# A change to a kernel

A Trainium2 kernel in raw Bass. Each change is traced through the code before it is run; then its result is given, and at the end why.

## The inputs

From the reference program:

~~~python
D_MODEL = 1024
BATCH = 1
SEQ = 256
DEPTH = 1
HEAD_DIM = 64
N_SWA_HEADS = 8
N_SWA_KV = 2
WINDOW = 128
BLOCK = 128
N_DSA_HEADS = 4
N_IDX_HEADS = 4
IDX_DIM = 64
TOPK_MAX = 256
N_MEM_HEADS = 4
MEM_LEN = 256
N_BRANCH = 3
D_FF = 4 * D_MODEL
ROPE_THETA = 10000.0
EPS = 1e-6
SWA_WIDTH = N_SWA_HEADS * HEAD_DIM
SWA_KV_WIDTH = N_SWA_KV * HEAD_DIM
DSA_WIDTH = N_DSA_HEADS * HEAD_DIM
MEM_WIDTH = N_MEM_HEADS * HEAD_DIM
IN_SPLITS = (SWA_WIDTH, SWA_KV_WIDTH, SWA_KV_WIDTH,
             DSA_WIDTH, HEAD_DIM, HEAD_DIM,
             N_IDX_HEADS * IDX_DIM, IDX_DIM, N_IDX_HEADS,
             MEM_WIDTH, N_BRANCH * D_MODEL)
D_IN = sum(IN_SPLITS)
DEPTH_2 = 2
N_A_LAYERS = DEPTH_2 // 2
N_B_LAYERS = DEPTH_2 - N_A_LAYERS
DN_ALPHA = (2.0 * DEPTH_2) ** 0.25
DN_BETA = (8.0 * DEPTH_2) ** -0.25
LN_EPS = 1e-5
FFN_DIM = int(math.ceil(8 * D_MODEL / 3 / 256)) * 256
SGU_HIDDEN = 4 * D_MODEL
SGU_HALF = SGU_HIDDEN // 2
SGU_GROUPS = 8
SGU_CHUNK = 128
N_HEADS = 16
def setup_inputs(seed=0):
    out = dict(first_inputs(seed))
    for name, value in second_inputs(seed + 1).items():
        if name != "x":
            out[name + "_2"] = value
    return out
def setup_inputs(seed=0):
    import zlib
    import numpy as np
    out = dict(_drawn_inputs(seed))
    spreads = {}
    factors = {'g_mix': 3.291,
     'b_gate': 8.0,
     'sinks': 23.624,
     'g_mem': 8.0,
     'g_mlp': 3.131,
     'g_final': 2.758,
     'rel_table_2': 4.062,
     'sgu_ln_g_2': 8.0,
     'sgu_ln_b_2': 51.02,
     'sgu_b_s_2': 4.737,
     'cmp_b1_2': 22.891}
    for name, (base, spread) in spreads.items():
        noise = np.random.default_rng([zlib.crc32(name.encode()), seed]).standard_normal(out[name].shape)
        drawn = base * np.exp(spread * noise) if base else spread * noise
        out[name] = jnp.asarray(drawn.astype(out[name].dtype))
    for name, factor in factors.items():
        out[name] = (out[name] * factor).astype(out[name].dtype)
    return out
~~~

## The kernel

This version passes the check below. Parts that the changes do not touch are left out, as marked.

~~~python
from contextlib import ExitStack
import numpy as np
import concourse.bass as bass
from concourse import mybir
F32 = mybir.dt.float32
I32 = mybir.dt.int32
BF16 = mybir.dt.bfloat16
F32R = mybir.dt.float32r
ACT = mybir.ActivationFunctionType
ALU = mybir.AluOpType
AX = mybir.AxisListType
P = 128
S = 256
NB = S // P
D = 1024
KT = D // P
HD = 64
# ... lines 18 to 48 left out
NH, NG = 16, 4
N_CMP = S // 16 - 1
CMP_KEYS = [sum(16 * n + 31 <= (b + 1) * P - 1 for n in range(N_CMP)) for b in range(NB)]
N_REL = 2 * P + P - 1
N_FFN = 4
MLP_BODY, FFN_BODY = 3, 2
V_BG, N_VEC = 0, 3
V_B1, V_PE, N_COLV = KT * N_VEC, KT * N_VEC + 4, KT * N_VEC + 4 + 32
# ... lines 57 to 96 left out
def plan_tiles():
# ... lines 98 to 102 left out
    def shared_norm(n, tiles):
        return half_norm(n, 0) + [("n", n, 1, 0), tiles[0], ("n", n, 1, 1), tiles[1]]
    def ffn(f):
        first = [("f", f, 0, t) for t in range(2)]
        rest = [(kind, f, c, t) for c in range(1, FFN_CHUNKS) for kind in ("a1", "a3") for t in range(2)]
        if f in TOK:
            return shared_norm(TOK[f], first) + rest[0:2] + [("ht", f)] + rest[2:]
        return first + rest
    def mix(steps):
        out = []
        for s in steps:
            if s[0] == "G":
                out += [("g", 2 * s[1] + s[2])]
            elif s[0] == "T":
                out += [("T", s[1], p) for p in range(4)]
        return out
    names += norm(0) + [("p", g, b) for g in range(2) for b in range(NB)]
    names += half_norm(1, 0) + [("p", 2, 0)] + half_norm(1, 1) + [("p", 2, 1), ("vec",)]
    names += [("p", 3, b) for b in range(NB)]
    names += [("mk", f) for f in range(2)] + [("mv", b) for b in range(NB)]
    names += [("g", 0)] + [("turn", i) for i in range(-(-N_TURN // 2))] + [("g", 1)]
    names += mix(MIX1)
    names += [("mw", j) for j in range(KT // 2)] + [("mg", ft) for ft in range(KT)]
    names += shared_norm(2, [("m", 0), ("m", 1)])
    names += [("ma", 2, 0), ("hm", 0), ("hm", 1), ("rel",), ("ma", 2, 1)]
    names += [("ma", c, f) for c in range(3, MLP_CHUNKS) for f in range(2)]
    names += ffn(0) + [("wst", i) for i in range(2)]
    names += shared_norm(4, [("sv", 0, b) for b in range(NB)])
    names += [("sv", g, b) for g in range(1, 4) for b in range(NB)]
    names += [("su", i) for i in range(15)] + [("mix", i) for i in range(2)] + [("su", 15)]
    names += [("mix", i) for i in range(2, 16)]
    names += ffn(1)
    names += shared_norm(6, [("kv", b) for b in range(NB)])
    names += [("kT", s, f) for s in (0, 1, 2, 4) for f in range(2)]
    third = ffn(2)
    names += [("cr", 0)] + [("ch", 0, m) for m in range(2)] + third[0:2]
    names += [("cr", 1)] + third[2:4] + [("ch", 1, m) for m in range(2)] + third[4:]
    names += [("n", 7, 0, 0), ("ck",), ("n", 7, 0, 1), ("n", 7, 1, 0), ("cv",), ("n", 7, 1, 1)]
    def probs(i):
        return [("pt", i, p) for p in range(4)]
    names += [("qg",)] + [("q", i) for i in range(4)] + [("q", 4), ("qt",), ("q", 5), ("cs", 0)] + probs(0)
    names += [("q", 6), ("ct", 0), ("ov", 0), ("q", 7), ("cs", 1)]
    for i in range(1, N_PAIR):
        names += probs(i) + [("ov", i)]
        if i == 2:
            names += [("ct", 1)]
    names += ffn(3) + norm(9)
    held, out, turn = [0] * 8, {}, 0
    begun = {}
    for seq, name in enumerate(names):
        if name[0] == "n" and name[1] in (3, 4, 5, 6, 8) and name[2:] == (0, 0):
            f = {n: f for f, n in TOK.items()}.get(name[1])
            tiles = {4: ("sv", 0), 6: ("kv",)}.get(name[1], ("f", f, 0))
            for tile in (name, tiles + (0,), ("n", name[1], 0, 1), tiles + (1,)):
                begun[tile], turn = turn % 4, turn + 1
        if name in SHARED_ACC:
            bank = SHARED_ACC[name]
        elif name in begun:
            bank = begun[name]
        elif name[0] == "m":
            bank = 3 * name[1]
        elif name[0] == "ma":
            bank = (2 * name[1] + name[2]) % MLP_BODY
        elif name[0:3] == ("n", 1, 1):
            bank = 6 + name[3]
        elif name[0:2] == ("p", 0):
            bank = 6 + name[2]
        elif name[0:2] == ("n", 2):
            bank = 2 + name[3]
        elif name[0] == "hm":
            bank = 3 * name[1]
        elif name[0] == "rel":
            bank = 6
        elif name[0] == "vec":
            bank = 5
        elif name == ("cr", 1):
            bank = 4
        elif name[0:2] == ("ch", 1):
# ... lines 181 to 254 left out
    at = 4 * n + 2 * b + h
    return at if at else 1
def rows_made(n, b, h):
    at = sum(3 if m in SHARED else 4 for m in range(n)) + 2 * b + h + 1
# ... lines 259 to 263 left out
def both(n, half):
    return (half, half + 2) if n < 2 else (2 * half, 2 * half + 1)
# ... lines 266 to 277 left out
def two_blocks(nc, t, out):
    ctx = ExitStack()
    with ctx:
        def sb(name, shape, dt=F32):
            return ctx.enter_context(nc.sbuf_tensor(name, shape, dt))
        def place(offset):
# ... lines 284 to 293 left out
        place(128)
# ... lines 295 to 302 left out
        place(128)
        with nc.sbuf_tensor("shared_rows", [P, 3 * MLP_BODY * 512], F32) as shared_rows:
            pass
        hid = sb("hid", [P, MLP_BODY, 512])
        hid_hi = sb("hid_hi", [P, MLP_BODY, 2, S], F32R)
        hid_lo = sb("hid_lo", [P, MLP_BODY, 2, S], F32R)
        hid_tok = hid[:, 2, :].rearrange("p (b c) -> p b c", b=NB)
        place(128)
# ... lines 311 to 316 left out
        place(192)
        split = sb("split", [P, SPLIT, 2, UNIT + SPARE], F32R)
        place(128)
# ... lines 320 to 322 left out
        colv = sb("colv", [P, N_COLV])
# ... lines 324 to 350 left out
        def take(at, *shape, of=None):
            n = int(np.prod(shape))
            a = (arena if of is None else of)[:, at[0]:at[0] + n]
            at[0] += n
            if len(shape) == 1:
                return a
            names = "abcd"[:len(shape)]
            return a.rearrange("p (%s) -> p %s" % (" ".join(names), " ".join(names)),
                               **{x: s for x, s in zip(names[:-1], shape[:-1])})
# ... lines 360 to 363 left out
        at = [0]
        memt = take(at, NB, D, of=shared_rows)
        vec_rows = take(at, D, of=shared_rows)[0:N_VEC]
        pe_rows = take(at, P, of=shared_rows)[0:32]
        b1_rows = take(at, P, of=shared_rows)[0:4]
        g_mix_rows = take(at, D, of=shared_rows)
        roped = take([0], NB, R_COLS, of=shared_rows)
        rel = [xn_flat.rearrange("p (h s) -> p h s", s=S), take([0], NH // 2, S, of=shared_rows)]
        at = [NH // 2 * S]
        pc = take(at, NB, NH, 32, of=shared_rows)
        pcT = take(at, NG, S, of=shared_rows)
        at = [2 * KT * S]
        rel_rows = take(at, NH)[0:33]
        onehot = take(at, N_REL)[0:33]
        rel_out = take(at, N_REL)
        rel_wide = take(at, P)[0:33]
        at = [2 * KT * S]
        proj = take(at, NB, C_GATE)
        qkT = take(at, N_TURN, S)
        rope_tmp = qkT[:].rearrange("p a s -> p (a s)")[:, 0:4 * NB * 10 * 32].rearrange(
            "p (x b h e) -> p x b h e", x=4, b=NB, h=10)
        gate_rest = take(at, 6, S)
        kmT = take(at, 2, S)
        vm = take(at, NB, S)
        isc = take(at, NB, S)
        maskD = take(at, NB, S)
        def gate_tile(i):
            return gate_rest[:, i, :] if i < 6 else shared_rows[:, (i - 6) * S:(i - 5) * S]
        both_hT = (hT_hi, hT_lo)
        both_two = (two[:, 0], two[:, 1])
        at = [0]
        uT = take(at, 16, S)
        vtok = take(at, NB, SGU)
        ws = vtok[:, 0, 0:GROUPS * P].rearrange("p (g s) -> p g s", g=GROUPS)
        wsT = take(at, GROUPS, P)
        sgu_g = take(at, SGU)
        sgu_b = take(at, SGU)
        bs_bc = take(at, GROUPS * P)
        at = [0]
        qT = take(at, 8, S)
        prob_late = take(at, 8, S)
        k_cmp = take(at, 2, 2, 2, S)
        k_att = take(at, 2, 2, 2, S)
        vv = take(at, 2 * NB, NG, HD)
        cx_all = take(at, 2 * 16 * NG * 16)
# ... lines 409 to 415 stand in the diff
        sc = take(at, 2, NB, 8, 16)
        cw2 = take(at, 2, 2, HD)
        nsa_g = take(at, NB, 3 * NH)
        nsa_gT = take(at, S)[0:3 * NH, :]
        rel_dram = nc.dram_tensor("rel_scratch", (NH, P, N_REL), F32, kind="Internal")
        ident = const[:, K_ID:K_ID + P]
        mask_swa = const[:, K_SWA:K_SWA + S]
        mask_causal = const[:, K_CAUSAL:K_CAUSAL + S]
        freq = const[:, K_FREQ:K_FREQ + 32]
        row_valid = const[:, K_ROW:K_ROW + 1]
        arrived = [sem(f"arrived{i}") for i in range(SLOTS)]
        half_done = sem("half_done")
        unit_used = sem("unit_used")
        hi_ready = sem("hi_ready")
        split_ready = sem("split_ready")
        hT_rounded = sem("hT_rounded")
        first_in, first_hi, first_lo = ([sem(f"first_{what}{u}") for u in range(2)] for what in ("in", "hi", "lo"))
        g_mix_in, g_mix_ready, g_mem_in = sem("g_mix_in"), sem("g_mix_ready"), sem("g_mem_in")
        g_mix_zeroed, ident_made = sem("g_mix_zeroed"), sem("ident_made")
        turned_by_dve = sem("turned_by_dve")
        tile_done = sem("tile_done")
        tile_read = [sem(f"tile_read{i}") for i in range(8)]
        x_in = [[sem("x_in00"), sem("x_in01")], [sem("x_in1")]]
        mem_in, ident_in, const_in, vec_in, rel_in, sink_ld, pos_in = (
            sem(n) for n in ("mem_in", "ident_in", "const_in", "vec_in", "rel_in", "sink_ld", "pos_in"))
        fills = sem("fills")
        gb_in = sem("gb_in")
        sgu_in = sem("sgu_in")
        cw2_in = sem("cw2_in")
        cmp_in, cmp_used = [sem(f"cmp_in{h}") for h in range(2)], sem("cmp_used")
        rel_wide_ready, rel_stored, rel_back = (
            sem("rel_wide_ready"), sem("rel_stored"), [sem(f"rel_back{i}") for i in range(2)])
        cols_ready = sem("cols_ready")
# ... lines 449 to 485 left out
        def frees(name):
            return tile_read[TILES[name][0]]
# ... lines 488 to 495 left out
        def halves(q, n):
            place = split_slot(q)
            if place == EXTRA:
                return [r.rearrange("p k s -> p (k s)")[:, 0:n] for r in both_two]
            if place == IN_ARENA:
                return [old_rows[:, part, 0:n] for part in range(2)]
            at = split_shift(q)
            return [split[:, place, part, at:at + n] for part in range(2)]
# ... lines 504 to 514 left out
        def attention(n):
            tiles = []
            if n < 2:
                for h in range(8):
# ... lines 519 to 521 left out
                    tiles.append((qkT[part, T_QS + j, n * P:(n + 1) * P], qkT[part, T_KS, 0:w], w,
                                  mask_swa[:, S - w:S], 0.125, sinks[:, h:h + 1],
                                  [proj[:, k, C_VS + kv * HD:C_VS + (kv + 1) * HD] for k in range(n + 1)],
                                  64 * (h % 2), (h // 2) * P))
            else:
                for b in range(NB):
                    for h in (0, 2, 1, 3):
# ... lines 529 to 531 left out
                        if n == 2:
                            tiles.append((qkT[part, T_QM + h // 2, qs], kmT[part, h // 2, :], S, zeros[:, :], 0.125,
                                          GONE, [vm[:, k, h * HD:(h + 1) * HD] for k in range(NB)], *o))
                        else:
                            w = P * (b + 1)
                            tiles.append((qkT[part, T_QD + h // 2, qs], qkT[part, T_KD, 0:w], w, maskD[:, b, 0:w],
                                          0.125, GONE,
                                          [proj[:, k, C_VD:C_VD + HD] for k in range(b + 1)], *o))
# ... lines 540 to 561 left out
        def _(sp):
# ... lines 563 to 567 left out
            def wide(w, c0, half, n=2 * UC):
                return up(w, c0, n)[:, half * 4:half * 4 + 4, :]
# ... lines 570 to 603 left out
            def load(name):
# ... lines 605 to 613 left out
                if from_two_places(name):
                    pair, half = wide_pair(name)
                    for j, (w, c0) in enumerate(pair):
                        sp.dma_start(ring[:, u % SLOTS, :].rearrange("p (k c) -> p k c", k=4)[:, :, j * UC:(j + 1) * UC],
                                     wide(w, c0, half, UC)).then_inc(arrived[u % SLOTS], 16)
# ... lines 619 to 718 left out
        def _(pe):
            owed = [0]
            def mm(o, lhsT, rhs, start, stop):
                ins = pe.matmul(o, lhsT, rhs, start=start, stop=stop)
                return ins
# ... lines 724 to 742 left out
            def up_T_split(o, unit, c0, n, norm=None, act=both_hT):
                for k in range(KT):
                    if norm is not None:
                        normed(norm, NB - 1, k)
                    for w, a, start, stop in passes(k, KT - 1):
                        ins = mm(o, unit[w][:, k, c0:c0 + n], two_streams(act[a][:, k, :]), start, stop)
# ... lines 749 to 751 left out
            def up_T_parts(o, unit, c0):
                for k in range(KT):
                    ins = mm(o[:, :], unit[0][:, k, c0:c0 + P],
# ... lines 755 to 757 left out
                for k in range(KT):
                    ins = mm(o[:, 0:S], unit[1][:, k, c0:c0 + P], two_streams(hT_hi[:, k, :]), False, k == KT - 1)
                return ins
            def up_tok_split(o, unit, n, b, act=both_hT):
                for k in range(KT):
                    for w, a, start, stop in passes(k, KT - 1):
                        ins = mm(o, act[a][:, k, b * P:(b + 1) * P], two_streams(unit[w][:, k, 0:n]), start,
# ... lines 765 to 768 left out
            def branch(o, unit, k0, ks, cols, at):
                for k in range(ks):
                    for w, a, start, stop in passes(k, ks - 1):
                        ins = mm(o, unit[w][:, k0 + k, cols], two_streams(both_two[a][:, at + k, :]), start,
# ... lines 773 to 775 left out
            def down_half(unit, act, b, opens=False):
                for k in range(2):
                    for w, a, start, _ in passes(k, 1):
                        for h in range(2):
                            ins = mm(acc[b * 2 + h][:, :], act(a, k)[:, b * P:(b + 1) * P],
# ... lines 781 to 787 left out
            def down_last(before, last, n):
                units = [before]
                def add(u, b, h, ks=range(2)):
                    unit, act = units[u]
                    for k in ks:
                        for w, a, _, stop in passes(k, 1):
                            ins = mm(acc[b * 2 + h][:, :], act(a, k)[:, b * P:(b + 1) * P],
# ... lines 795 to 808 left out
                if n in SHARED:
                    unit, act = units[1]
                    for j, (k, w, a) in enumerate((k, w, a) for k in range(2) for w, a in ((0, 0), (0, 1), (1, 0))):
                        if j == 2:
                            turn_rows(n, 0, 0)
                        ins = mm(acc[3][:, :], act(a, k)[:, P:2 * P], two_streams(unit[w][:, k, 512:1024]), False, j == 5)
# ... lines 815 to 821 left out
            def wide_products(o, name, half, b, w, a, ks=range(4), stop=False):
                unit = parts(name, 4)
                for k in ks:
                    start = (half, k, w, a) == (0, 0, 0, 0)
                    ins = mm(o[:, :], both_hT[a][:, 4 * half + k, b * P:(b + 1) * P], two_streams(unit[w][:, k, :]),
# ... lines 827 to 893 left out
            def keep_warm(n):
                nil = zeros[:, :].bitcast(BF16)
                for _ in range(n):
                    settle(mm(acc[2][:, :], nil[:, 0:P], nil[:, 0:512], True, True))
# ... lines 898 to 900 left out
            def spread_gain():
# ... lines 902 to 904 left out
                for h in range(2):
                    settle(mm(acc[h][:, :], one_row[used], g_mix_rows[used, h * 512:(h + 1) * 512], True, True
# ... lines 907 to 971 left out
            place = open_tile(("vec",))
            for k in range(KT):
                settle(turn(place[:, k * N_VEC:(k + 1) * N_VEC], vec_rows[:, k * P:(k + 1) * P], N_VEC))
            turn(place[:, V_B1:V_B1 + 4], b1_rows, 4)
            turn(place[:, V_PE:V_PE + 32], pe_rows, 32).then_inc(tile_done, 1)
            have(("proj", WIDE_PROJ))
            for b in range(NB):
                n = C_GATE - WIDE_PROJ * UC
                place = open_tile(("p", 3, b))
                up_tok_split(place[:, 0:n], parts(("proj", WIDE_PROJ), KT), n, b).then_inc(tile_done, 1)
# ... lines 982 to 1018 left out
            def index_scores(half):
                tiles = [open_pair(("I", 2 * half + a)) for a in range(2)]
                for b in range(NB):
                    w = P * (b + 1)
                    for a in range(2):
                        part = slice(64 * a, 64 * a + 64)
                        ins = mm(tiles[a][:, b * S:b * S + w], qkT[part, T_QI + half, b * P:(b + 1) * P],
# ... lines 1026 to 1030 left out
            def score_pairs(n, half):
                tiles = attention(n)
                pairs = both(n, half)
                o = [open_pair((n, p)) for p in pairs]
                for a in range(2):
                    for p, bank in zip(pairs, o):
                        q, k, w = tiles[2 * p + a][:3]
                        ins = mm(bank[:, a * S:a * S + w], q, k, True, True)
# ... lines 1039 to 1055 left out
            def values(n, pairs):
# ... lines 1057 to 1065 left out
                for p, a, k in order:
                    _, _, w, _, _, _, v, part, col = tiles[2 * p + a]
                    last = k == w // P - 1
                    ins = mm(o_bank[part:part + 64, col:col + P], v[k], probT[:, (4 * n + p) % 4, a, k, :], k == 0, last)
# ... lines 1070 to 1074 left out
            def batch(step):
# ... lines 1076 to 1082 left out
                else:
                    for half in range(2):
                        values(n, both(n, half))
# ... lines 1086 to 1117 left out
            def mlp(n):
                def turn_hidden(c):
# ... lines 1120 to 1122 left out
                    for ft in range(2):
                        for b in range(NB):
                            ins = turn(o[:, ft * S + b * P:ft * S + (b + 1) * P],
                                       hid[:, c, b * S + ft * P:b * S + (ft + 1) * P])
# ... lines 1127 to 1160 left out
                mm(o[:, 0:N_REL], rel_wide, onehot, True, True).then_inc(tile_done, 1)
# ... lines 1162 to 1178 left out
            def ffn(f, between=None):
# ... lines 1180 to 1216 left out
                def chunk(c):
# ... lines 1218 to 1225 left out
                    if c == 0 and f not in TOK:
                        for m in range(2):
                            tile_copied(pe, ("ch", 1, m))
# ... lines 1229 to 1274 left out
            def mix(ft):
                g = ft // 2
                o = open_tile(("mix", ft))
                for b in range(NB):
                    ins = mm(o[:, b * P:(b + 1) * P], vtok[:, b, ft * P:(ft + 1) * P], wsT[:, g, :], True, True)
# ... lines 1280 to 1309 left out
                for f in range(2):
                    up_T_split(tiles[f][:, 0:S], parts(("kv", s), KT), f * P, P).then_inc(tile_done, 1)
                owed[0] += 1
            def compress(s):
                o = open_tile(("cr", s))
                pe.wait_ge(cx_ready, s + 1)
                for h in range(2):
                    pe.wait_ge(cmp_in[h], 16 * (s + 1))
                    for j in range(8):
                        part = slice(64 * (j % 2), 64 * (j % 2) + 64)
                        ins = mm(o[part, 0:S], cx[:, s, 8 * h + j].rearrange("p g i -> p (g i)"), cmp_w[h][:, j, :],
                                 h == 0 and j < 2, h == 1 and j >= 6)
                        if j < 7:
                            settle(ins)
                    ins.then_inc(tile_done if h else cmp_used, 1)
            def turn_compressed(s):
                tile_copied(pe, ("cr", s))
                for m in range(2):
                    o = open_tile(("ch", s, m))
                    for half in range(2):
                        ins = mm(o[:, 0:HD], hid_tok[:, s, m * P:(m + 1) * P], ident[:, 64 * half:64 * half + 64],
                                 half == 0, half == 1)
                    ins.then_inc(tile_done, 1)
            compress(0)
            def compression(step):
                if step == 1:
                    compress(1)
                else:
                    turn_compressed(step // 2)
            ffn(2, compression)
            pe.wait_ge(cw2_in, 32)
            for m in range(2):
                tile_copied(pe, ("ch", 0, m))
            o = open_tile(("ck",))
# ... lines 1344 to 1367 stand in the diff
            firsts = {}
            def first_queries(j, passes, h):
                _, unit, n = places[j]
                for w, a in passes:
                    for k in range(4 * h, 4 * h + 4):
                        ins = mm(firsts[j][0:n, 0:S], unit[w][:, k, 0:n], two_streams(both_hT[a][:, k, :]),
                                 (w, a, k) == (0, 0, 0), (w, a, k) == (0, 1, KT - 1))
                        if (w, a, k) == (0, 0, 0):
                            settle(ins)
                return ins
            for j in range(2):
                firsts[j] = open_tile(places[j][0])
            by_high, by_low = ((0, 0), (1, 0)), ((0, 1),)
            for b in range(NB):
                pe.wait_ge(hT_rounded, rounded_rows(7, b, 0))
            first_queries(0, by_high, 0)
            first_queries(1, by_high[0:1], 0)
            turn_rows(7, 1, 1)
            first_queries(1, by_high[1:2], 0)
            for b in range(NB):
                tile_copied(pe, ("n", 7, b, 0))
            for j in range(2):
                first_queries(j, by_low, 0)
            for b in range(NB):
                pe.wait_ge(hT_rounded, rounded_rows(7, b, 1))
            for j in range(2):
                first_queries(j, by_high, 1)
            for b in range(NB):
                tile_copied(pe, ("n", 7, b, 1))
            first_queries(0, by_low, 1).then_inc(tile_done, 1)
            owed[0] += 1
            first_queries(1, by_low, 1).then_inc(tile_done, 1)
            def queries(i):
                have(("q", i // 2))
# ... lines 1402 to 1411 left out
            def pair_scores(i, b):
                if b == 0:
                    tile_copied(pe, ("q", i))
                for br in range(2):
                    for hh in range(2):
# ... lines 1417 to 1420 left out
                        ins = mm(pair_bank(i, p)[:, br * S:br * S + w], qT[part, i, b * P:(b + 1) * P],
# ... lines 1422 to 1426 left out
            def compressed_scores(c):
# ... lines 1428 to 1430 left out
                for b in range(NB):
                    for i in range(4):
                        ins = mm(o[:, b * P + i * 32:b * P + (i + 1) * 32], qT[:, 4 * c + i, b * P:(b + 1) * P],
# ... lines 1434 to 1455 left out
            def pair_values(i):
# ... lines 1457 to 1462 left out
                for hh in range(2):
                    r = (2 * i + hh) % 4
                    settle(mm(heads[hh], vc[:, g, r * HD:(r + 1) * HD], pcT[:, g, :], True, False))
                for br in range(2):
                    for hh in range(2):
                        mm(heads[hh][:, P:S], vv[:, br * NB + 1, g, :], probT[:, 2 + hh, br, 1, :], False, False)
                for br in range(2):
                    for hh in range(2):
                        ins = mm(heads[hh], vv[:, br * NB, g, :], probT[:, hh:4:2, br, 0, :], False, br == 1)
# ... lines 1472 to 1478 left out
            for name in (("kT", 2, 1), ("kT", 4, 1), ("kv", 1), ("ck",), ("cv",)):
# ... lines 1480 to 1526 left out
        def _(act):
# ... lines 1528 to 1544 left out
            def deviation(n, b):
                act.wait_ge(var_ready, NB * n + b + 1)
                src = msq[:, b:b + 1] if n < 4 else mv[:, b, 1:2]
                act.activation(sd[:, b:b + 1], src, ACT.Sqrt,
                               bias=eps[:, 0:1] if n < 4 else eps[:, 1:2]).then_inc(sd_ready, 1)
# ... lines 1550 to 1557 left out
            def scale_second_half(n):
# ... lines 1559 to 1566 left out
                act.activation(dst, src, ACT.Identity, bias=shift[:, 0:1], scale=rstd[:, 0:1]).then_inc(rows_scaled, 1)
# ... lines 1568 to 1581 left out
            def copy_tile(name, dst, cols=S):
                o = tile_ready(act, name)
                act.activation(dst, o[:, 0:cols], ACT.Copy).then_inc(frees(name), 1)
            def copy_streams(name, dst, cols=S, scale=1.0):
                o = tile_ready(act, name)
                act.activation(in_order(dst), from_streams(o[:, 0:cols]), ACT.Copy, scale=scale).then_inc(frees(name), 1)
# ... lines 1588 to 1645 left out
            def gate(i, f):
# ... lines 1647 to 1649 left out
                act.activation(in_order(gate_tile(f)), from_streams(o[:, 0:S]), ACT.Tanh, scale=0.5,
                               bias=colv[:, row:row + 1]).then_inc(frees(("g", f)), 1)
# ... lines 1652 to 1658 left out
            def exps(n):
# ... lines 1660 to 1663 left out
                for k, tile in enumerate(attention(n)):
# ... lines 1665 to 1667 left out
                    ins = act.activation(s, s, ACT.Exp, bias=neg_max[:, m, k:k + 1], accum_out=row_sum[:, m, k:k + 1])
# ... lines 1669 to 1677 left out
            def copy_probs(n):
                tiles = attention(n)
                for p in range(4):
# ... lines 1681 to 1686 left out
                    act.activation(dst, src, ACT.Copy).then_inc(frees(("T", n, p)), 1)
# ... lines 1688 to 1813 left out
            def gelu_v(g, b):
                o = tile_ready(act, ("sv", g, b))
                act.activation(in_order(vtok[:, b, g * 2 * UC:(g + 1) * 2 * UC]), from_streams(o[:, :]),
                               ACT.Gelu).then_inc(frees(("sv", g, b)), 1)
            shared_norm(4, mixer[2], ACT.Gelu, lambda: gelu_v(0, 0))
# ... lines 1819 to 1826 left out
            for i in range(8):
                for f in range(2):
                    o = tile_ready(act, ("su", 2 * i + f))
                    act.activation(in_order(uT[:, 2 * i + f, :]), from_streams(o[:, 0:S]), ACT.Gelu).then_inc(frees(("su", 2 * i + f)), 1)
                round_unit(mixer[i + 11])
                if i == 1:
                    for b in range(NB):
                        act.wait_ge(sgu_var, b + 1)
                        act.activation(sd[:, b:b + 1], mv[:, b, 1:2], ACT.Sqrt, bias=eps[:, 1:2]).then_inc(sgu_sd, 1)
            for i in range(3, 7):
                round_unit(("so", i))
            round_unit(("w1", 1, 0))
            round_unit(("so", 7))
            round_unit(("w3", 1, 0))
            shared_norm(5, ("w1", 1, 1), ACT.Silu)
            ffn(1, (("kv", 3), ("kv", 5)))
            def copy_values(b):
                o = tile_ready(act, ("kv", b))
                rows = vv.rearrange("p (t b) g d -> p t b (g d)", t=2)[:, :, b, :]
                act.activation(rows, from_streams(o[:, :]), ACT.Copy).then_inc(frees(("kv", b)), 1)
            shared_norm(6, ("kv", 0), None, lambda: copy_values(0))
            round_unit(("kv", 1))
            copy_values(1)
            round_unit(("kv", 2))
            key_slot = {0: 0, 1: 1, 2: 2, 4: 3}
            for s in KV_ORDER[2:]:
                for f in range(2):
                    copy_streams(("kT", s, f), keys(key_slot[s], 0)[:, f, :])
                tile_copied(act, ("kT", s, 1))
                for half in range(2):
                    act.dma_start(keys(key_slot[s], 1)[64 * (1 - half):64 * (1 - half) + 64],
                                  keys(key_slot[s], 0)[64 * half:64 * half + 64]).then_inc(k_swapped[key_slot[s]], 16)
                if s == 0:
                    round_unit(("kv", 4))
                if s == 2:
                    round_unit(("w1", 2, 0))
            act.wait_ge(fills, 4)
# ... lines 1864 to 1872 stand in the diff
            copy_raw(0)
            round_unit(("w3", 2, 0))
            def compression(step):
                if step == 1:
                    copy_raw(1)
                else:
                    compressed(step // 2)
            ffn(2, (("qg", 0), ("q", 0)), compression)
            def copy_compressed():
                o = tile_ready(act, ("ck",))
                for half in range(2):
                    part = slice(64 * half, 64 * half + 64)
                    ins = act.activation(kcT[part, :, half, :],
                                         o[part, 0:P].rearrange("p (g i) -> p g i", g=NG)[:, :, 0:16], ACT.Copy)
                ins.then_inc(frees(("ck",)), 1)
            load_table(ACT.Sqrt)
            deviation(7, 0)
            scale_second_half(7)
            round_turned(7, 0, (0,))
            round_unit(("q", 1))
            deviation(7, 1)
            copy_compressed()
            round_turned(7, 0, (1,))
            for h in range(2):
                round_turned(7, 1, (h,))
            o = tile_ready(act, ("cv",))
            for r in range(4):
                part = slice(32 * r, 32 * r + 32)
                ins = act.activation(vc[part, :, r * HD:(r + 1) * HD], o[part, 0:S].rearrange("p (g d) -> p g d", g=NG),
                                     ACT.Copy)
            ins.then_inc(frees(("cv",)), 1)
            o = tile_ready(act, ("qg",))
            act.activation(in_order(nsa_gT), from_streams(o[0:3 * NH, 0:S]), ACT.Tanh, scale=0.5).then_inc(frees(("qg",)), 1)
            def queries(i):
                copy_streams(("q", i), qT[:, i, :], scale=HD ** -0.5)
            def pair_exps(i, pairs=range(4)):
                m = i % PROBS
                for p in pairs:
                    act.wait_ge(score_taken, 4 * i + p + 1)
                    for k in (2 * p, 2 * p + 1):
                        s = prob[pair_place(i)][:, k, 0:P * (p // 2 + 1)]
                        ins = act.activation(s, s, ACT.Exp, bias=neg_max[:, m, k:k + 1], scale=-1.0,
# ... lines 1915 to 1917 left out
            def pair_probs(i):
                for p in range(4):
                    o = tile_ready(act, ("pt", i, p))
                    w = P * (p // 2 + 1)
                    act.activation(probT[:, p].rearrange("p a k q -> p a (k q)")[:, :, 0:w],
                                   o[:, :].rearrange("p (a s) -> p a s", a=2)[:, :, 0:w],
                                   ACT.Copy).then_inc(frees(("pt", i, p)), 1)
            def compressed_exps(c):
                act.wait_ge(cscore_ready, c + 1)
                v = sc[:, c].rearrange("p b h i -> p (b h) i")[:, :, 0:N_CMP]
                act.activation(v, v, ACT.Exp).then_inc(cexp_ready, 1)
            def compressed_probs(c):
                o = tile_ready(act, ("ct", c))
                act.activation(pcT[:, 2 * c:2 * c + 2, :].rearrange("p g q -> p (g q)"), o[:, :],
                               ACT.Copy).then_inc(frees(("ct", c)), 1)
# ... lines 1933 to 1991 left out
            act.activation(r, r, ACT.Identity, bias=last_shift[:, 0:1], scale=rstd[:, 0:1]).then_inc(last_centred, 1)
# ... lines 1993 to 1996 left out
            for q in (2, 3):
                r = resid[:, 1, q * 256:(q + 1) * 256]
                act.activation(r, r, ACT.Identity, bias=minus_mean[:, 0:1]).then_inc(last_centred, 1)
# ... lines 2000 to 2002 left out
        def _(dve):
# ... lines 2004 to 2111 left out
            def low_turned(n, b, h):
# ... lines 2113 to 2118 left out
                place = (slice(None), slice(4 * h, 4 * h + 4), slice(b * P, (b + 1) * P))
                hi, lo = (two[:, 0], two[:, 1]) if n == 1 else (hT_hi, hT_lo)
                dve.tensor_tensor(lo[place], o[:, :].rearrange("p (k s) -> p k s", k=4),
                                  hi[place].bitcast(F32), ALU.subtract).then_inc(frees(name), 1)
# ... lines 2123 to 2176 left out
            dve.tensor_copy(colv[:], o[:, 0:N_COLV]).then_inc(frees(("vec",)), 1)
            tile_copied(dve, ("vec",))
            half_bias = colv[:, 0:KT * N_VEC]
# ... lines 2180 to 2183 left out
            def rope(c0, nh, places):
                v = proj[:, :, c0:c0 + nh * HD].rearrange("p b (h e) -> p b h e", e=HD)
# ... lines 2186 to 2192 left out
                for half, (a, b, op) in enumerate(((0, 1, ALU.subtract), (2, 3, ALU.add))):
                    for h0, n, dst in places:
                        ins = dve.tensor_tensor(dst[:, :, :, half * 32:half * 32 + 32], tmp[a][:, :, h0:h0 + n, :],
                                                tmp[b][:, :, h0:h0 + n, :], op)
                return ins
            def heads(tile, n):
                return roped[:, :, tile * P:tile * P + n * HD].rearrange("p b (h e) -> p b h e", e=HD)
# ... lines 2200 to 2213 left out
            link(dve.tensor_scalar(wsc[:], proj[:, :, C_WI:C_WI + N_IDX], N_IDX ** -0.5 * HD ** -0.5, None, ALU.mult))
# ... lines 2215 to 2242 left out
            def maxima(n, half):
                m = prob_place(n)
                if half == 0 and prob_held(n) is not None:
                    dve.wait_ge(tile_done, TILES[("T", prob_held(n), 3)][2] + 1)
                tiles = attention(n)
                for p in both(n, half):
# ... lines 2249 to 2257 left out
                if half == 0 and n != 3:
                    return
                dve.wait_ge(score_read[pair % 3], pair // 3 + 1)
                made = slice(4 * half, 4 * half + 4) if n == 3 else slice(0, 8)
# ... lines 2262 to 2333 left out
            for j in range(KT // 2):
                o = tile_ready(dve, ("mw", j))
                gated_branch(2 * j, o[:, 0:S])
                gated_branch(2 * j + 1, o[:, S:2 * S]).then_inc(frees(("mw", j)), 1)
# ... lines 2338 to 2340 left out
            for ft in range(KT):
# ... lines 2342 to 2345 left out
                dve.sem_inc(frees(("mg", ft)), 1)
# ... lines 2347 to 2363 left out
            def mlp():
                first = ("mu", 1)
                def hidden(c, i=None):
# ... lines 2367 to 2376 left out
                    dve.scalar_tensor_tensor(out=hid[:, x, :], in0=act_out[:, x, :], scalar=0.0, in1=act_out[:, x, :],
                                             op0=ALU.max, op1=ALU.mult).then_inc(hid_made, 1)
                    dve.wait_ge(hid_made, t0 + (c + 1 - 2))
                    split_hidden(t0 + (c + 1 - 2), (hid[:, x, :], hid_hi[:, x], hid_lo[:, x])).then_inc(hid_ready, 1)
                def last_hidden():
# ... lines 2382 to 2384 left out
                    for f in range(2):
# ... lines 2386 to 2388 left out
                        add_parts(act_out[:, x, part], bank).then_inc(frees(name), 1)
                        tile_copied(dve, name)
                        dve.scalar_tensor_tensor(out=hid[:, x, part], in0=act_out[:, x, part], scalar=0.0,
                                                 in1=act_out[:, x, part], op0=ALU.max, op1=ALU.mult).then_inc(hid_made, 1)
                        dve.wait_ge(hid_made, c - 1 + f)
                        ins = split_hidden(c - 1 + f, (hid[:, x, part], hid_hi[:, x, f], hid_lo[:, x, f]))
                    ins.then_inc(hid_ready, 1)
                def by_tokens(b):
# ... lines 2397 to 2399 left out
                    dve.tensor_tensor(hid[:, 0:2, b * S:(b + 1) * S], from_streams(act_out[:, bank, :]),
                                      from_streams(banks[bank][:, :]), ALU.mult).then_inc(frees(name), 1)
                def low_hidden(c):
                    o = tile_ready(dve, ("hm", c))
                    dve.wait_ge(ht_rounded, c + 1)
                    dve.tensor_tensor(hid_lo[:, c].rearrange("p f s -> p (f s)"), o[:, :],
                                      hid_hi[:, c].rearrange("p f s -> p (f s)").bitcast(F32),
                                      ALU.subtract).then_inc(frees(("hm", c)), 1)
# ... lines 2408 to 2420 left out
                dve.tensor_copy(rel_out, o[:, 0:N_REL]).then_inc(frees(("rel",)), 1)
# ... lines 2422 to 2438 left out
            def ffn(f, following):
# ... lines 2440 to 2449 left out
                def low_hidden():
                    o = tile_ready(dve, ("ht", f))
                    dve.wait_ge(ht_rounded, 2 + sorted(TOK).index(f) + 1)
                    dve.tensor_tensor(hid_lo[:, 0].rearrange("p f s -> p (f s)"), o[:, :],
                                      hid_hi[:, 0].rearrange("p f s -> p (f s)").bitcast(F32),
                                      ALU.subtract).then_inc(frees(("ht", f)), 1)
# ... lines 2456 to 2482 left out
                def hidden(c, ft, i=None):
# ... lines 2484 to 2489 left out
                    raw = hid[:, ft, 0:S]
# ... lines 2491 to 2495 left out
                def first_hidden(ft):
# ... lines 2497 to 2500 left out
                    raw = hid[:, ft, 0:S]
# ... lines 2502 to 2587 left out
            def gated(i):
                if i >= MLP_BODY:
                    dve.wait_ge(unit_used, UNITS[("so", i - MLP_BODY)] + 1)
                for ft in (2 * i, 2 * i + 1):
                    tile_copied(dve, ("su", ft))
                    o = tile_ready(dve, ("mix", ft))
                    raw = hid[:, ft % 2, 0:S]
                    bias = bs_bc[:, ft // 2 * P:(ft // 2 + 1) * P].unsqueeze(1).to_broadcast([P, NB, P])
                    dve.tensor_tensor(raw.rearrange("p (b s) -> p b s", s=P), o[:, 0:S].rearrange("p (b s) -> p b s", s=P),
                                      bias, ALU.add).then_inc(frees(("mix", ft)), 1)
# ... lines 2598 to 2620 left out
            for s in range(2):
                tile_copied(dve, ("kT", s, 1))
                dve.wait_ge(k_swapped[s], 32)
                for g in range(NG):
                    for odd in range(2):
# ... lines 2626 to 2628 left out
                        pe_col = colv[part, V_PE + 16 * s:V_PE + 16 * s + 16].unsqueeze(2).to_broadcast([64, 16, N_CMP])
                        for half in range(2):
                            ins = dve.tensor_tensor(cx[part, s, 8 * half:8 * half + 8, g, 0:N_CMP],
                                                    rows[:, :, half:half + N_CMP], pe_col[:, 8 * half:8 * half + 8, :],
# ... lines 2633 to 2663 left out
            def compressed_maxima(c):
# ... lines 2665 to 2671 left out
                ins.then_inc(frees(("cs", c)), 1)
                tile_copied(dve, ("cs", c))
                v = sc[:, c].rearrange("p b h i -> p (b h) i")[:, :, 0:N_CMP]
                link(dve.tensor_reduce(cmax[:], v, AX.X, ALU.max))
                dve.tensor_tensor(v, v, cmax[:].unsqueeze(2).to_broadcast([P, NH, N_CMP]),
                                  ALU.subtract).then_inc(cscore_ready, 1)
            def compressed_weights(c):
                dve.wait_ge(cexp_ready, c + 1)
                v = sc[:, c].rearrange("p b h i -> p (b h) i")[:, :, 0:N_CMP]
# ... lines 2681 to 2686 left out
                for b in range(NB):
                    ins = dve.tensor_tensor(pc[:, b, 8 * c:8 * c + 8, 0:N_CMP], sc[:, c, b, :, 0:N_CMP],
                                            r[:, b].unsqueeze(2).to_broadcast([P, 8, N_CMP]), ALU.mult)
# ... lines 2690 to 2702 left out
            def low_attended(i):
                dve.wait_ge(attended_rounded, i + 1)
                o = tile_ready(dve, ("ov", i))
                dve.tensor_tensor(hT_lo[:, i, :], o[:, 0:S], hT_hi[:, i, :].bitcast(F32),
                                  ALU.subtract).then_inc(frees(("ov", i)), 1)
# ... lines 2708 to 2720 left out
            dve.tensor_scalar(nsa_g.rearrange("p b c -> p (b c)"), o[:, 0:NB * 3 * NH], 1.0, 0.5,
                              ALU.add, ALU.mult).then_inc(frees(("qt",)), 1)
# ... lines 2723 to 2790 left out
        def _(pool):
# ... lines 2792 to 2845 left out
            rest_of_low(("mu", 1))
            second_half(2)
            load_rows(3)
            tile_copied(pool, ("rel",))
            copies = NH // REL_PARTS
            rows = rel_dram.ap().rearrange("h (r i) n -> (h r) i n", r=P // NH)
            for j in range(REL_PARTS):
                pool.wait_ge(hid_ready, j + 3)
                pool.dma_start(rows[:, j * copies:(j + 1) * copies, :],
                               rel_out.unsqueeze(1).to_broadcast([P, copies, N_REL])).then_inc(rel_stored, 16)
            def chunk_of_first(c):
                pool.wait_ge(hid_ready, MLP_CHUNKS + c)
            rest_of_low(("w3", 0, 0))
            second_half(3)
            chunk_of_first(2)
            load_rows(4)
            chunk_of_first(3)
            pool.wait_ge(rel_stored, 16 * REL_PARTS)
            pool.dma_start(rel[0], bass.AP(rel_dram, P - 1, [[N_REL - 1, P], [P * N_REL, NH // 2], [1, S]])
                           ).then_inc(rel_back[0], 16)
            chunk_of_first(4)
            pool.dma_start(ws, t["sgu_w_s_2"][0].rearrange("g p s -> p g s")).then_inc(sgu_in, 16)
            chunk_of_first(5)
            pool.dma_start(sgu_g, t["sgu_ln_g_2"][0].partition_broadcast(P)).then_inc(sgu_in, 16)
            chunk_of_first(6)
            pool.dma_start(sgu_b, t["sgu_ln_b_2"][0].partition_broadcast(P)).then_inc(sgu_in, 16)
            chunk_of_first(7)
            pool.dma_start(bs_bc, t["sgu_b_s_2"][0].rearrange("g p -> (g p)").partition_broadcast(P)).then_inc(sgu_in, 16)
            pool.wait_ge(sgu_in, 16 * 4)
            pool.affine_select(out=ws, in_=ws, compare_op=ALU.is_ge, fill=0.0, base=0,
                               pattern=[[0, GROUPS], [-1, P]], channel_multiplier=1).then_inc(ws_ready, 1)
            second_half(4)
            load_rows(5)
            second_half(5)
# ... lines 2880 to 2886 stand in the diff
            pool.memset(cx, 0.0).then_inc(fills, 1)
            rest_of_low(("kv", KV_ORDER[1]))
            second_half(6)
            load_rows(7)
            second_half(7)
            load_rows(8)
            pool.memset(pc, 0.0).then_inc(fills, 1)
            pool.dma_start(rel[1], bass.AP(rel_dram, P - 1 + NH // 2 * P * N_REL,
                                           [[N_REL - 1, P], [P * N_REL, NH // 2], [1, S]])).then_inc(rel_back[1], 16)
            rest_of_low(("w3", 3, 0))
            second_half(8)
            load_rows(9)
            pool.wait_ge(gb_in, gain_loads(9))
            pool.wait_ge(last_centred, 1)
            r = resid[:, 0, 0:512]
            pool.tensor_tensor(r, r, gain_bc[:, 0:512], ALU.mult).then_inc(gained, 1)
            pool.wait_ge(gained, 1)
            pool.tensor_tensor(r, r, bias_bc[:, 0:512], ALU.add).then_inc(out_ready[0][0], 1)
            for q in (2, 3):
                pool.wait_ge(last_centred, q)
                r = resid[:, 1, q * 256:(q + 1) * 256]
                pool.tensor_tensor(r, r, gain_bc[:, q * 256:(q + 1) * 256], ALU.mult).then_inc(gained, 1)
NAMES = ["x", "mem", "positions", "g_mix", "w_in", "b_gate", "sinks", "g_mem", "w_mem_kv", "w_proj_swa",
         "w_proj_dsa", "w_proj_mem", "w_out", "g_mlp", "w_mlp_in", "w_mlp_out", "g_final", "rel_table_2",
         "ln_g_2", "ln_b_2", "ffn_w1_2", "ffn_w3_2", "ffn_w2_2", "sgu_w_in_2", "sgu_ln_g_2", "sgu_ln_b_2",
         "sgu_w_s_2", "sgu_b_s_2", "sgu_w_out_2", "kv_w_2", "cmp_pe_2", "cmp_w1_2", "cmp_b1_2", "cmp_w2_2",
         "nsa_w_qg_2", "nsa_w_o_2"]
def shape_constants():
    q, k = np.arange(P)[:, None], np.arange(P)[None, :]
    consts = np.zeros((P, N_CONST), np.float32)
    consts[:, K_ID:K_ID + P] = np.eye(P)
    diag = np.where(k <= q, 0.0, NEG)
    consts[:, K_SWA:K_SWA + P] = np.where(k > q, 0.0, NEG)
    consts[:, K_SWA + P:K_SWA + S] = diag
    consts[:, K_CAUSAL + P:K_CAUSAL + S] = diag
    half = np.arange(32, dtype=np.float32)
    consts[:, K_FREQ:K_FREQ + 32] = np.power(np.float32(10000.0), -half / np.float32(32))
# ... lines 2924 to 2946 left out
~~~

## The check

Each version is built for the chip and then run in the instruction-level simulator with its race detector on. The run must end, and the outputs must be finite and agree with the reference within bounds. A version can fail by a data race, a semaphore race, a deadlock, NaN or inf, wrong values, a read of memory that it has not written, or a refusal by the build. The simulator fills memory that was never written with NaN and refuses most reads of bytes that still belong to an earlier tile.

## Change 1, to the kernel above

~~~diff
--- before.py
+++ after.py
@@ -409,7 +409,9 @@
         cx = cx_all.rearrange("p (s j g i) -> p s j g i", s=2, j=16, g=NG)
         prob = [cx_all.rearrange("p (k s) -> p k s", k=8), k_cmp.rearrange("p a b c s -> p (a b c) s"), prob_late,
                 xn_flat.rearrange("p (k s) -> p k s", k=8)]
-        hidc = take(at, 2, 2, NG, 32)
+        hid_keys_values = take(at, 6, NG, 32)
+        hidc = hid_keys_values[:, 0:2]
+        hid_twice = hid_keys_values[:, 2:6].rearrange("p a g i -> p (a g i)").rearrange("p (m g c) -> p m g c", m=2, g=NG)
         kcT = take(at, NG, 2, 16)
         cmp_w = [a.rearrange("p a s -> p (a s)").rearrange("p (k c) -> p k c", k=KT) for a in (qT, prob_late)]
         vc = take(at, NG, 4 * HD)
@@ -1344,24 +1346,22 @@
             for half in range(2):
                 for m in range(2):
                     ins = mm(o[half * 64:half * 64 + 64, 0:P], cw2[:, 0, m, :],
-                             hidc[:, 0, m].rearrange("p g i -> p (g i)"), m == 0, m == 1)
+                             hidc[:, m].rearrange("p g i -> p (g i)"), m == 0, m == 1)
                     settle(ins)
             ins.then_inc(tile_done, 1)
             for m in range(2):
                 tile_copied(pe, ("ch", 1, m))
             o = open_tile(("cv",))
-            def compressed_values(rs):
-                for r in rs:
-                    for g in range(NG):
-                        for m in range(2):
-                            ins = mm(o[32 * r:32 * r + 32, g * HD:(g + 1) * HD], hidc[:, 1, m, g, :], cw2[:, 1, m, :],
-                                     m == 0, m == 1)
+            def compressed_values(half):
+                for g in range(NG):
+                    for m in range(2):
+                        ins = mm(o[64 * half:64 * half + 64, g * HD:(g + 1) * HD], hid_twice[:, m, g, :], cw2[:, 1, m, :],
+                                 m == 0, m == 1)
                 return ins
-            compressed_values(range(0, 2))
+            compressed_values(0)
             turn_rows(7, 0, 1)
-            compressed_values(range(2, 3))
+            compressed_values(1).then_inc(tile_done, 1)
             turn_rows(7, 1, 0)
-            compressed_values(range(3, 4)).then_inc(tile_done, 1)
             have(("qg", 0))
             have(("q", 0))
             places = [(("qg",), parts(("qg", 0), KT), 3 * NH), (("q", 0), parts(("q", 0), KT), P)]
@@ -1864,9 +1864,15 @@
             def compressed(s):
                 for m in range(2):
                     o = tile_ready(act, ("ch", s, m))
-                    act.activation(hidc[:, s, m, :, 0:N_CMP], o[:, 0:HD].rearrange("p (g i) -> p g i", g=NG)[:, :, 0:N_CMP],
-                                   ACT.Gelu, bias=colv[:, V_B1 + 2 * s + m:V_B1 + 2 * s + m + 1]).then_inc(
-                                       frees(("ch", s, m)), 1)
+                    hid = o[:, 0:HD].rearrange("p (g i) -> p g i", g=NG)[:, :, 0:N_CMP]
+                    if s == 0:
+                        places = [hidc[:, m, :, 0:N_CMP]]
+                    else:
+                        places = [hid_twice[:, m, :, 32 * r:32 * r + N_CMP] for r in range(2)]
+                    for place in places:
+                        ins = act.activation(place, hid, ACT.Gelu,
+                                             bias=colv[:, V_B1 + 2 * s + m:V_B1 + 2 * s + m + 1])
+                    ins.then_inc(frees(("ch", s, m)), 1)
             def copy_raw(s):
                 o = tile_ready(act, ("cr", s))
                 act.activation(hid_tok[:, s, :], o[:, 0:S], ACT.Copy).then_inc(frees(("cr", s)), 1)
@@ -2880,7 +2886,7 @@
             load_rows(6)
             for s in range(2):
                 pool.dma_start(cw2[:, s], t["cmp_w2_2"][s].rearrange("(m p) d -> p m d", p=P)).then_inc(cw2_in, 16)
-            pool.memset(hidc, 0.0)
+            pool.memset(hid_keys_values, 0.0)
             pool.memset(sc, NEG)
             pool.memset(vc, 0.0)
             pool.memset(kcT, 0.0).then_inc(fills, 1)
~~~

### Trace

1. The hunks in order.
- Layout: `hidc` (2, 2, NG, 32) becomes the first two planes of `hid_keys_values` (6, NG, 32). `hid_twice` views planes 2 to 5. Every later buffer from `kcT` on moves.
- PE `ck`: the index becomes `hidc[:, m]`.
- PE `cv`: four passes of 32 output partitions become two of 64. The `tile_done` increment for `cv` moves from after `turn_rows(7, 1, 0)` to before it.
- ACT `compressed(s)`: for s == 1 two Gelus go into `hid_twice`, with one increment of `frees(("ch", s, m))`.
- Pool: the memset covers `hid_keys_values`.

2. Layout sizes in floats per partition. qT 2048, prob_late 4096, k_cmp 6144, k_att 8192, vv 9216, cx_all 2·16·4·16 = 2048 ending at 11264. `hid_keys_values` takes 6·4·32 = 768 and ends at 12032, where it was 11776 before. kcT ends at 12160, vc 13184, sc 13696, cw2 13952, nsa_g 14048, nsa_gT 14304. The SGU layout of the same arena is uT 4096, vtok 8192, wsT 9216, sgu_g 11264, sgu_b 13312, bs_bc 14336, taking SGU as `SGU_HALF` = 2048 and GROUPS as 8. So 14304 stays below a layout already placed there, and space closes.

3. Do the shifted buffers meet a different older tenant? `hid_keys_values` (11264..12032), kcT and vc (12032..13184) lie in sgu_b. sc (13184..13696) crosses sgu_b and bs_bc, and at its old place 12928..13440 it crossed the same two. cw2 (13696..13952) lies in bs_bc, as at 13440..13696. Each keeps its set of SGU tenants, and the Pool waits in `second_half(5)` and `load_rows(6)` stand before both versions' writes. The bodies of those helpers are left out, but nothing in the order against these tenants changes.

4. View shape of `hid_twice`. Planes 2:6 are contiguous, 4·4·32 = 512 floats, split as m=2, g=4, c=64. For m=1, g=3 the offset inside is 256 + 192 = 448, ending at 512. ACT writes `32 * r:32 * r + N_CMP`, with N_CMP = 256/16 − 1 = 15: columns 0..14 and 32..46. Columns 15..31 and 47..63 come from the Pool memset of all six planes, ahead of `fills`, and ACT has `act.wait_ge(fills, 4)` before `copy_raw(0)`. No NaN reaches the matmul from here.

5. Row mapping of `cv`. lhsT is [128, 64], the output `o[64 * half:64 * half + 64, ...]`. Row 64·half + 32·r + i carries compressed key i, so all four 32-row copies exist, and `vc[part, :, r * HD:(r + 1) * HD]` with `part = 32 * r` reads what it read before. Output starts 0 and 64 are legal column positions. Values close.

6. Written bits in `cv`. For g=0, m=0 starts and clears the bank over two quadrants, then m=1 adds. g=1 starts and clears again, but g=0 is complete and its data stays, since per the Trainium skill's PSUM page `first_mm` clears bits and not data. The same holds to g=3, in both halves.

7. Gelu handover. For s=1, m=0 two activations read the `ch` bank and the increment hangs on the second. ACT is a strict FIFO queue, so its completion follows the first. PE waits by `tile_copied(pe, ("ch", 1, m))` before `cv`. For s=0 there is one write to `hidc[:, m, :, 0:N_CMP]`, and `ck` reads `hidc[:, m]` as [P, 128]. Both names agree with their writers.

8. The moved increment. `tile_done` is one counter for all tiles, and a reader's threshold comes from the tile's position in `names`, as in `dve.wait_ge(tile_done, TILES[("T", prob_held(n), 3)][2] + 1)`. The plan says `("n", 7, 0, 0), ("ck",), ("n", 7, 0, 1), ("n", 7, 1, 0), ("cv",), ("n", 7, 1, 1)`, and the diff leaves that line alone. Does PE still increment in that order?

9. Let the count be N after `ck`. Old code: `turn_rows(7, 0, 1)` gives N+1, `turn_rows(7, 1, 0)` gives N+2, `compressed_values(range(3, 4)).then_inc(tile_done, 1)` gives N+3. This matches the plan: n701 at N+1, n710 at N+2, cv at N+3. New code: n701 gives N+1, `compressed_values(1).then_inc(tile_done, 1)` gives N+2, `turn_rows(7, 1, 0)` gives N+3. So the threshold N+2 of ("n", 7, 1, 0) is now met by the increment of `cv`. The body of `turn_rows` is left out; that it signals once per call is taken from how the old sequence fits the plan.

10. Who waits on N+2? ACT runs `round_turned(7, 0, (1,))`, then `for h in range(2): round_turned(7, 1, (h,))`. The h=0 trip needs tile ("n", 7, 1, 0). Its wait passes once the last `cv` matmul completes, while PE has yet to issue or finish the transposes into that bank. Does another wait close it? Earlier ACT waits concern `ck` and n701, both before n710 on PE. `deviation(7, 1)` waits on DVE statistics, which says nothing of the transposes. ACT's read and PE's write of that bank are therefore unordered.

11. Could PE order itself behind ACT? PE's wait for a free bank concerns the earlier tenant, not this read. Afterwards PE waits `hT_rounded` for `rounded_rows(7, b, 0)`, which ACT may now signal from stale data. The counter still reaches N+3 and nothing hangs. The `cv` reader waits N+3, which implies `cv` is complete. n711 is later and unaffected. Only n710 loses its order.

12. Is it instead a semaphore race? All these increments come from PE in program order, so each threshold is met by one definite increment. The fault lies in the access it should guard: PE writes the n710 bank while ACT may read it, which is also the bank conflict the PSUM page warns of.

13. Weighing. Layout, row mapping, zero fill and Gelu handover hold. The `tile_done` increment of `cv` now precedes that of ("n", 7, 1, 0) against an unchanged plan, so ACT's rounding of that tile has no order with its transposes on any schedule. The race detector should report that first. Stale or wrong values would be the consequence if it let the read through.

Verdict before the run: it fails with a data race (chance of passing: 4 in 100).

### Result

The version failed with a data race.

~~~text
PsumBankConflict: PSUM bank conflict (core 0): PE WRITE(bank6) and the earlier Activation READ(bank6) both use PSUM bank 6, partitions 0-31, and nothing orders them: the earlier instruction is Activation instruction #509 and engine PE is only synchronized with Activation instructions through #505.
Prior Instruction I-9036 : ACT Activation wait:S[tile_done]>=323 out=[dt.float32r@hT_set+128:[[4096, 128], [256, 4], [1, 128]]] in=[dt.float32@bank6_set:[[512, 128], [1, 512]], 0, 1, 0] func=ActivationFunctionType.Copy  update:S[hT_rounded]++1
Current Instruction I-6382 :  PE Matmult wait:S[tile_read6]>=4 out=[dt.float32@bank6_set:[[512, 128], [1, 128]]] in=[dt.float32@const_set:[[673, 128], [1, 128]], dt.float32@resid_set+1024:[[2048, 128], [1, 128]]] start_tensor_calc=True stop_tensor_calc=True is_transpose=True tile_size=(128, 128) tile_position=(0, 0) 
~~~

## Trying a fix

Steps 8 to 10 found it: Activation's wait `tile_done` >= 323 is for ("n", 7, 1, 0), but `cv` supplies that count before PE's transposes write bank 6. The repair must signal `cv` after `turn_rows(7, 1, 0)`; moving that call first leaves the plan and both halves alone.

~~~diff
--- before.py
+++ after.py
@@ -1361,6 +1361,6 @@
             compressed_values(0)
             turn_rows(7, 0, 1)
+            turn_rows(7, 1, 0)
             compressed_values(1).then_inc(tile_done, 1)
-            turn_rows(7, 1, 0)
             have(("qg", 0))
             have(("q", 0))
~~~

PE again signals ("n", 7, 0, 1), ("n", 7, 1, 0) and then `cv`, as planned, so count 323 follows the transposes. The passing version already kept the `cv` tile open across both calls, and its last pass followed them, so no new circular wait is expected. The remaining risk is a fault hidden until now in the 64-partition products, the moved buffers or left-out helpers; these look sound, so passing is likely. Chance of passing: 91 in 100.

The patched version passed the check.

The run confirms that with `cv` signalled after `turn_rows(7, 1, 0)` the check passes; no chip run was made. The patch cures the fault. It gives up the change's placing of half 1 before that call. "The repair must signal `cv` after `turn_rows(7, 1, 0)`" is too strong: the plan line could instead list ("cv",) before ("n", 7, 1, 0), which would move the thresholds to match. It rests on partly left-out code that assigns banks from the plan. The hunks were not tested singly.

## Why change 1 failed

Each reader's threshold on `tile_done` comes from its tile's place in `names`, so PE has to signal tiles in that order. The rule comes from the code. Before the change, the last `cv` pass, which carried the increment, stood after `turn_rows(7, 1, 0)`.

A chip would be harmed (not run): the rounding could take stale bank contents, and the PSUM page says a simultaneous PE write and ScalarE read of one bank and quadrant raises an error and returns wrong data.

The trace in hindsight. The forecast before the failing run was right. Steps 8 to 10 decided it, and they hold. Step 11 foresaw that PE's own wait for a free bank "concerns the earlier tenant".

Step 9 assumed one signal per call of `turn_rows`, whose body is left out; the reported wait and the pass after the two lines were swapped support it. Steps 2 and 3 rested on SGU and GROUPS values and on the left-out bodies of `second_half` and `load_rows`. The failing run does not settle the layout, the row copies or the two Gelus; the patched version keeps all of them and passed in the simulator.

To carry over. When an increment of a counter shared by many tiles is moved past another tile's increment, recount the sequence against the plan that computes each reader's threshold. A total that still comes out right can hide a reader released too early.
